# A change to a kernel

A Trainium2 kernel in Tile. Each change is traced through the code before it is run; then its result is given, and at the end why.

## The inputs

From the reference program:

~~~python
D_MODEL = 1024
BATCH = 1
SEQ = 1024
DEPTH = 1
DEC_BATCH = 8
DEC_SEQ = 8
PAST_LEN = 8192
PAGE_SIZE = 128
EPS = 1e-6
POOL_WINDOWS = (2, 4, 8, 16)
N_POOL_GROUPS = len(POOL_WINDOWS)
D_POOL = D_MODEL // 2
POOL_GROUP = D_POOL // N_POOL_GROUPS
POOL_BUF = max(POOL_WINDOWS) - 1
SSM_EXPAND = 2
D_INNER = SSM_EXPAND * D_MODEL
HEAD_DIM = 64
N_HEADS = D_INNER // HEAD_DIM
N_BC_GROUPS = 4
HEADS_PER_GROUP = N_HEADS // N_BC_GROUPS
D_STATE = 128
CONV_W = 4
D_XBC = D_INNER + 2 * N_BC_GROUPS * D_STATE
CHUNK = 128
N_BRANCH = 2
SPLITS = (D_POOL, 2 * D_POOL, 2 * D_POOL + D_INNER, 2 * D_POOL + D_INNER + D_XBC,
          2 * D_POOL + D_INNER + D_XBC + N_HEADS)
IN_COLS = 2 * D_POOL + D_INNER + D_XBC + N_HEADS + N_BRANCH * D_MODEL
kernel_name = "pool_ssd_gated_hybrid_step"
_drawn_inputs = setup_inputs
def setup_inputs(seed: int = 0) -> dict:
    key = jax.random.key(seed)
    ks = jax.random.split(key, 24)
    nrm = lambda k, shape, s: jax.random.normal(k, shape, jnp.float32) * s
    dt0 = jnp.exp(jax.random.uniform(ks[13], (DEPTH, N_HEADS), jnp.float32, np.log(1e-3), np.log(1e-1)))
    return {
        "x_prompt": nrm(ks[0], (BATCH, SEQ, D_MODEL), 1.0),
        "x_sample": nrm(ks[1], (DEC_BATCH, DEC_SEQ, D_MODEL), 1.0),
        "state_pool": nrm(ks[2], (DEPTH, DEC_BATCH, POOL_BUF, D_POOL), 1.0),
        "state_conv": nrm(ks[3], (DEPTH, DEC_BATCH, CONV_W - 1, D_XBC), 1.0),
        "state_ssm": nrm(ks[4], (DEPTH, DEC_BATCH, N_HEADS, HEAD_DIM, D_STATE), 0.5),
        "c_prompt": nrm(ks[5], (BATCH, D_MODEL), 1.0),
        "c_sample": nrm(ks[6], (DEC_BATCH, D_MODEL), 1.0),
        "w_ada": nrm(ks[7], (DEPTH, D_MODEL, 3 * D_MODEL), 0.5 * D_MODEL ** -0.5),
        "b_ada": nrm(ks[8], (DEPTH, 3 * D_MODEL), 0.02),
        "norm_g": 1.0 + nrm(ks[9], (DEPTH, D_MODEL), 0.05),
        "w_in": nrm(ks[10], (DEPTH, D_MODEL, IN_COLS), D_MODEL ** -0.5),
        "conv_w": nrm(ks[11], (DEPTH, CONV_W, D_XBC), CONV_W ** -0.5),
        "conv_b": nrm(ks[12], (DEPTH, D_XBC), 0.02),
        "dt_bias": dt0 + jnp.log(-jnp.expm1(-dt0)),
        "a_log": jnp.log(jax.random.uniform(ks[14], (DEPTH, N_HEADS), jnp.float32, 1.0, 16.0)),
        "d_skip": 1.0 + nrm(ks[15], (DEPTH, N_HEADS), 0.1),
        "ssm_norm_g": 1.0 + nrm(ks[16], (DEPTH, D_INNER), 0.05),
        "pool_w": nrm(ks[17], (DEPTH, N_POOL_GROUPS, POOL_GROUP, POOL_GROUP), POOL_GROUP ** -0.5),
        "pool_scale": 1.0 + nrm(ks[18], (DEPTH, D_POOL), 0.1),
        "w_pool_out": nrm(ks[19], (DEPTH, D_POOL, D_MODEL), D_POOL ** -0.5),
        "w_ssm_out": nrm(ks[20], (DEPTH, D_INNER, D_MODEL), D_INNER ** -0.5),
        "w_o": nrm(ks[21], (DEPTH, D_MODEL, D_MODEL), D_MODEL ** -0.5),
        "final_g": 1.0 + nrm(ks[22], (D_MODEL,), 0.05),
    }
def setup_inputs(seed=0):
    import zlib
    import numpy as np
    out = dict(_drawn_inputs(seed))
    spreads = {}
    factors = {'d_skip': 8.0, 'ssm_norm_g': 7.011, 'pool_scale': 5.987}
    for name, (base, spread) in spreads.items():
        noise = np.random.default_rng([zlib.crc32(name.encode()), seed]).standard_normal(out[name].shape)
        drawn = base * np.exp(spread * noise) if base else spread * noise
        out[name] = __import__('jax').numpy.asarray(drawn.astype(out[name].dtype))
    for name, factor in factors.items():
        out[name] = (out[name] * factor).astype(out[name].dtype)
    return out
~~~

## The kernel

This version passes the check below. Parts that the changes do not touch are left out, as marked.

~~~python
from contextlib import ExitStack
import concourse.bass as bass
import concourse.tile as tile
from concourse import mybir
from concourse.masks import make_identity
from concourse._compat import with_exitstack
F32 = mybir.dt.float32
F32R = mybir.dt.float32r
AF = mybir.ActivationFunctionType
ALU = mybir.AluOpType
PSUM = bass.MemoryType.PSUM
# ... lines 12 to 17 stand in the diff
KT = D // P
SEQ = 1024
NB = 8
NS = 64
T = SEQ + NS
DI = 2048
NH = 32
NG = 4
DP = 512
DX = 3072
CH = 128
NC = SEQ // CH
EPS = 1e-6
C_UP, C_ZP, C_Z, C_X, C_DT, C_G = 0, 512, 1024, 3072, 6144, 6176
BLK = ((0, 384), (384, 384), (768, 320))
# ... lines 33 to 40 left out
):
    nc = tc.nc
    uid = [0]
    def nm(s):
        uid[0] += 1
        return f"{s}_{uid[0]}"
    cp = ctx.enter_context(tc.tile_pool(name="cp", bufs=1))
    hp = ctx.enter_context(tc.tile_pool(name="hp", bufs=16))
    gp = ctx.enter_context(tc.tile_pool(name="gp", bufs=13))
    wp = ctx.enter_context(tc.tile_pool(name="wp", bufs=3))
    sm = ctx.enter_context(tc.tile_pool(name="sm", bufs=2))
    dr = ctx.enter_context(tc.tile_pool(name="dr", bufs=1, space=DRAM))
    psA = ctx.enter_context(tc.tile_pool(name="psA", bufs=3, space=PSUM))
    psB = ctx.enter_context(tc.tile_pool(name="psB", bufs=5, space=PSUM))
    sp_cm = tc.tile_pool(name="sp", bufs=2)
    sp = sp_cm.__enter__()
    def G(shape, dt=F32):
        return gp.tile(shape, dt, tag="G", name=nm("G"))
    def H(shape, dt=F32R):
        return hp.tile(shape, dt, tag="H", name=nm("H"))
    def R(shape=(P, T), dt=F32):
        return sp.tile(list(shape), dt, tag="rp", name=nm("rp"), bufs=3)
    def PB():
        return psB.tile([P, 512], F32, tag="ps", name=nm("ps"))
    def PA():
        return psA.tile([P, 512], F32, tag="mm", name=nm("mm"))
    def const(shape, name, dt=F32):
        return cp.tile(shape, dt, tag=name, name=name)
    load = nc.sync.dma_start
    store_ = nc.scalar.dma_start
    mm = nc.tensor.matmul
    act = nc.scalar.activation
    V = nc.vector
    ident = const([P, P], "ident")
# ... lines 75 to 90 left out
    eps = const([P, 1], "eps")
# ... lines 92 to 98 left out
    va = sp.tile([120, P], F32, tag="va", name="va", bufs=2)
    vb = sp.tile([44, P], F32, tag="va", name="vb", bufs=2)
# ... lines 101 to 103 left out
    store_(vb[40:44, :], pool_scale[0].rearrange("(m p) -> m p", p=P))
    act(c9, c9, AF.Silu)
    scT = const([P, KT, NB + 1], "scT")
    scs = const([P, KT, 2, NB + 1], "scs", F32R)
    ps = PB()
    for k in range(KT):
        nc.tensor.transpose(ps[:, k * 9:k * 9 + 9], c9[:, k * P:(k + 1) * P], ident[:9, :9])
    V.tensor_copy(scT, ps[:, :72].rearrange("p (k b) -> p k b", b=9))
    V.tensor_copy(scs[:, :, 0, :], scT)
    V.tensor_tensor(scs[:, :, 1, :], scT, scs[:, :, 0, :].bitcast(F32), ALU.subtract)
    vT = const([P, 44], "vT")
    ps = PB()
    nc.tensor.transpose(ps[:, :44], vb, ident[:44, :44])
# ... lines 117 to 148 stand in the diff
        pv = ps[:, :144].rearrange("p (j a b) -> p j a b", a=2, b=9)
        mh_ = md[:, 8 * half:8 * half + 8, :]
        V.tensor_tensor(mh_, pv[:, :, 0, :], vT[:, 8 * half:8 * half + 8].unsqueeze(2).to_broadcast([P, 8, 9]), ALU.add)
# ... lines 152 to 199 stand in the diff
            ps = PA()
            for k in range(nk):
                hi, lo = w[k // 4]
                a, b = hi[:, k % 4, :ncols], lo[:, k % 4, :ncols]
                mm(ps[:ncols, :n], a, rh[k][:, o:o + n], start=(k == 0), stop=False)
                mm(ps[:ncols, :n], a, rl[k][:, o:o + n], start=False, stop=False)
                mm(ps[:ncols, :n], b, rh[k][:, o:o + n], start=False, stop=(k == nk - 1))
            with tc.high_priority(PRI):
# ... lines 208 to 215 stand in the diff
        load(dtb[:, 0:1], dt_bias[0].rearrange("(h o) -> h o", o=1))
        for hh in range(2):
            load(Dv[64 * hh:64 * hh + 64, :], d_skip[0].rearrange("(m h) -> h m", h=2)[hh].partition_broadcast(64),
                 allow_slow_non_contiguous=True)
# ... lines 220 to 225 stand in the diff
    acs_d = dr.tile([NH, T], F32, tag="acs_d", name="acs_d")
    E_d = dr.tile([NH, T], F32, tag="E_d", name="E_d")
    dtT = sp.tile([P, 9, NH], F32, tag="dtT", name="dtT", bufs=1)
    acT = sp.tile([P, 9, NH], F32, tag="acT", name="acT", bufs=1)
    wdT = sp.tile([P, 9, NH], F32, tag="wdT", name="wdT", bufs=1)
    wd3 = sp.tile([96, 2, NH], F32, tag="wd3", name="wd3", bufs=1)
    blk3 = sp.tile([96, 4], F32, tag="blk3", name="blk3", bufs=1)
# ... lines 233 to 240 stand in the diff
        F = 9 * NH
        ps = PB()
        V.memset(ps[NS:, 8 * NH:F], 0.0)
        for c in range(9):
            n = P if c < 8 else NS
            nc.tensor.transpose(ps[:n, c * NH:(c + 1) * NH], s[:, c * P:c * P + n], ident[:NH, :NH])
        def tmp(tag, bufs):
            return sp.tile([P, 512], F32, tag=tag, name=nm(tag), bufs=bufs)[:, :F]
        x = tmp("xd", 2)
        V.tensor_copy(x, ps[:, :F])
        r, e, q, s2, p = tmp("xd", 2), tmp("xw", 1), tmp("h0", 2), tmp("h0", 2), tmp("hT", 1)
        V.tensor_scalar(r, x, 0.0, None, ALU.max)
        act(e, x, AF.Abs)
# ... lines 254 to 267 left out
            act(A, A, AF.Exp)
        a = q
        V.scalar_tensor_tensor(a.rearrange("p (c h) -> p c h", h=NH), dtT, -1.0,
                               A.unsqueeze(1).to_broadcast([P, 9, NH]), ALU.mult, ALU.mult)
        pa = PB()
        mm(pa[:, :256], mask, a[:, :256], start=True, stop=True)
        mm(pa[:NS, 256:F], maskS.rearrange("p b i -> p (b i)"), a[:NS, 256:F], start=True, stop=True)
        pt = PB()
        mm(pt[:, :256], ones, a[:, :256], start=True, stop=True)
        mm(pt[:NS, 256:F], blkS, a[:NS, 256:F], start=True, stop=True)
        ac = acT.rearrange("p c h -> p (c h)")
        wd = wdT.rearrange("p c h -> p (c h)")
        for n, f in ((P, slice(0, 256)), (NS, slice(256, F))):
# ... lines 281 to 291 stand in the diff
            cs = range(c0, min(c0 + 4, 9))
            n = sum(P if c < 8 else NS for c in cs)
            ps = PB()
            for c in cs:
                m = P if c < 8 else NS
# ... lines 297 to 314 stand in the diff
            def done(o, n, ps):
                e = min(o + n, SEQ) - o
                act(up[:, 15 + o:15 + o + e], ps[:, :e], AF.Copy)
                if e < n:
                    act(us[:, :, 15:23], ps[:, e:n].rearrange("p (b t) -> p b t", t=8), AF.Copy)
            yield done
            V.memset(up[:, 0:15], 0.0)
            ps = PB()
            nc.tensor.transpose(ps[:, :120], stp, ident[:120, :120])
            V.tensor_copy(us[:, :, 0:15], ps[:, :120].rearrange("p (b t) -> p b t", t=15))
            u64 = sp.tile([P, NB, 8], F32, tag="hT", name=nm("u64"), bufs=1)
            nc.gpsimd.tensor_copy(u64, us[:, :, 15:23])
            ps = PB()
            nc.tensor.transpose(ps[:15, :P], up[:, SEQ:SEQ + 15], ident)
            nc.tensor.transpose(ps[:NS, P:2 * P], u64.rearrange("p b t -> p (b t)"), ident)
            o15 = sp.tile([NS, 2, P], F32, tag="xw", name=nm("o15"), bufs=1)
# ... lines 331 to 340 left out
                bv = sp.tile([P, NB, 23], F32, tag="hst", name=nm("bv"))
# ... lines 342 to 345 left out
            d = G([P, T])
            V.scalar_tensor_tensor(d[:, :SEQ], a[:, 15:], 1.0 / wn, up[:, 15:], ALU.mult, ALU.subtract)
            e = sm.tile([P, 15], F32, tag="edge", name=nm("edge"), bufs=1)
            V.tensor_tensor(e[:, :wn - 1], a[:, 15:15 + wn - 1], rc[:, :wn - 1], ALU.mult)
            V.tensor_tensor(d[:, :wn - 1], e[:, :wn - 1], up[:, 15:15 + wn - 1], ALU.subtract)
            V.scalar_tensor_tensor(d[:, SEQ:].rearrange("p (b t) -> p b t", t=8), av[:, :, 15:], 1.0 / wn,
                                   us[:, :, 15:], ALU.mult, ALU.subtract)
            y = G([P, T])
            for o, n in BLK:
                ps = PB()
                mm(ps[:, :n], pwt[:, gi, :], d[:, o:o + n], start=True, stop=True)
                act(y[:, o:o + n], ps[:, :n], AF.Copy, scale=pscl[:, gi:gi + 1])
            yp_[gi] = y
# ... lines 359 to 365 stand in the diff
            y = yp_[gi]
            V.tensor_tensor(y, y, sz, ALU.mult)
            hi, lo = G([P, T], F32R), G([P, T], F32R)
            act(hi, y, AF.Copy)
            V.tensor_tensor(lo, y, hi.bitcast(F32), ALU.subtract)
            ph_[gi], pl_[gi] = hi, lo
        return run
    def projected(f):
        def run(w):
            it = f(w)
            done = next(it)
            proj(w, done)
            for _ in it:
# ... lines 379 to 393 stand in the diff
            pass
    gs_d = [dr.tile([P, T], F32, tag=f"gs{m}", name=f"gs{m}") for m in range(8)]
    m1_d = [dr.tile([P, T], F32, tag=f"m1{m}", name=f"m1{m}") for m in range(8)]
    P_d = [dr.tile([P, T], F32, tag=f"P{m}", name=f"P{m}") for m in range(8)]
    def P_unit(m):
        def run(w):
            pt = G([P, T])
            def done(o, n, ps):
                act(pt[:, o:o + n], ps[:, :n], AF.Copy)
            gemm(w, ph_, pl_, 4, done)
            store_(P_d[m], pt)
        return run
    def gpool_unit(m):
        def run(w):
            pt = R()
            load(pt, P_d[m])
            sg = G([P, T])
            def done(o, n, ps):
                act(sg[:, o:o + n], ps[:, :n], AF.Sigmoid)
                nc.gpsimd.tensor_tensor(pt[:, o:o + n], pt[:, o:o + n], sg[:, o:o + n], ALU.mult)
            proj(w, done)
            store_(m1_d[m], pt)
        return run
    def gssm_unit(m):
        def run(w):
            sg = G([P, T])
            def done(o, n, ps):
                act(sg[:, o:o + n], ps[:, :n], AF.Sigmoid)
            proj(w, done)
# ... lines 423 to 440 stand in the diff
            rp = R([P, 3 + SEQ])
            rsm = sm.tile([P, NB, 11], F32, tag="rsm", name=nm("rsm"), bufs=2)
            V.memset(rp[:, 0:3], 0.0)
            stc = sm.tile([24, P], F32, tag="stc", name=nm("stc"), bufs=2)
            load(stc, state_conv[0, :, :, mc * P:(mc + 1) * P].rearrange("b t c -> (b t) c"))
            ps = PB()
            nc.tensor.transpose(ps[:, :24], stc, ident[:24, :24])
            act(rsm[:, :, 0:3], ps[:, :24].rearrange("p (b t) -> p b t", t=3), AF.Copy)
            def done(o, n, ps):
                e = min(o + n, SEQ) - o
                act(rp[:, 3 + o:3 + o + e], ps[:, :e], AF.Copy)
                if e < n:
                    act(rsm[:, :, 3:11], ps[:, e:n].rearrange("p (b t) -> p b t", t=8), AF.Copy)
            proj(w, done)
            t27 = sm.tile([P, 27], F32, tag="t27", name=nm("t27"), bufs=2)
            nc.gpsimd.tensor_copy(t27[:, 0:3], rp[:, SEQ:SEQ + 3])
            nc.gpsimd.tensor_copy(t27[:, 3:27].rearrange("p (b t) -> p b t", t=3), rsm[:, :, 8:11])
            ps = PB()
            nc.tensor.transpose(ps[:27, :P], t27, ident)
            o27 = sm.tile([27, P], F32, tag="o27", name=nm("o27"), bufs=2)
            act(o27, ps[:27, :P], AF.Copy)
            store_(new_conv_p[0, 0, :, mc * P:(mc + 1) * P], o27[0:3])
            store_(new_conv_s[0, :, :, mc * P:(mc + 1) * P], o27[3:27])
            d = G([P, T])
            dv = d[:, SEQ:].rearrange("p (b t) -> p b t", t=8)
            V.tensor_scalar(d[:, :SEQ], rp[:, 0:SEQ], cvT[:, mc:mc + 1], cvT[:, 96 + mc:97 + mc], ALU.mult, ALU.add)
            V.tensor_scalar(dv, rsm[:, :, 0:8], cvT[:, mc:mc + 1], cvT[:, 96 + mc:97 + mc], ALU.mult, ALU.add)
            for k in range(1, 4):
                cw = cvT[:, 24 * k + mc:24 * k + mc + 1]
                V.scalar_tensor_tensor(d[:, :SEQ], rp[:, k:k + SEQ], cw, d[:, :SEQ], ALU.mult, ALU.add)
                V.scalar_tensor_tensor(dv, rsm[:, :, k:k + 8], cw, dv, ALU.mult, ALU.add)
            act(d, d, AF.Silu)
            store(d)
        return run
    xt_ = [None] * 16
# ... lines 476 to 480 left out
    hst = [None] * NG
    def ssd_chunk(g, c):
        S = P if c < NC else NS
        o = c * P
        Bf, Cf = Bt_[g], Ct_[g]
        dec = sp.tile([P, 8, P], F32, tag="dec", name=nm("dec"))
        load(dec[:S, :, :S], acs_d[8 * g:8 * g + 8, o:o + S].partition_broadcast(S))
        if c > 0:
            E2 = sp.tile([P, 4, P], F32, tag="E2", name=nm("E2"))
            for hh in range(2):
                load(E2[64 * hh:64 * hh + 64, :, :S],
                     E_d[8 * g:8 * g + 8, o:o + S].rearrange("(q h) t -> h q t", h=2)[hh].partition_broadcast(64))
        px = PB()
        for q in range(4):
            nc.tensor.transpose(px[:S, q * P:(q + 1) * P], xt_[4 * g + q][:, o:o + S], ident)
        pxv = px[:S].rearrange("p (h d) -> p h d", d=64)
        xd = sp.tile([P, 8, 64], F32, tag="xd", name=nm("xd"))
        V.tensor_tensor(xd[:S], pxv, dtT[:S, c, 8 * g:8 * g + 8].unsqueeze(2).to_broadcast([S, 8, 64]), ALU.mult)
        if c < NC:
            xw = sp.tile([P, 8, 64], F32, tag="xw", name=nm("xw"), bufs=1)
            nc.gpsimd.tensor_tensor(xw, xd, wdT[:, c, 8 * g:8 * g + 8].unsqueeze(2).to_broadcast([P, 8, 64]), ALU.mult)
# ... lines 502 to 509 stand in the diff
        V.tensor_tensor(cb[:S, :S], pc[:S, :S],
                        mask[:S, :S] if c < NC else maskS.rearrange("p b i -> p (b i)"), ALU.mult)
        for h in range(8):
            V.tensor_scalar(dec[:S, h, :S], dec[:S, h, :S], acT[:S, c, 8 * g + h:8 * g + h + 1], 0.0,
                            ALU.subtract, ALU.min)
        act(dec[:S, :, :S], dec[:S, :, :S], AF.Exp)
        V.tensor_tensor(dec[:S, :, :S], dec[:S, :, :S], cb[:S, :S].unsqueeze(1).to_broadcast([S, 8, S]), ALU.mult)
        pi = PB()
        for h in range(8):
            q, hh = divmod(h, 2)
            mm(pi[64 * hh:64 * hh + 64, q * S:(q + 1) * S], xd[:S, h, :], dec[:S, h, :S], start=True, stop=True)
        if c == NC:
            pn = PB()
            rep = R([P, 5, 2, 3, 32])
            for q in range(5):
                src = xt_[4 * g + q] if q < 4 else Bf
                nc.gpsimd.tensor_copy(rep[:, q], src[:, o:o + S].rearrange("p (a i) -> p a i", i=32)
                                      .unsqueeze(2).to_broadcast([P, 2, 3, 32]))
            for hf in range(2):
                px = PB()
                for q in range(4):
                    nc.tensor.transpose(px[:96, q * P:(q + 1) * P], rep[:, q, hf].rearrange("p a i -> p (a i)"), ident)
                pb = PB()
                nc.tensor.transpose(pb[:96, :P], rep[:, 4, hf].rearrange("p a i -> p (a i)"), ident)
                xs = sp.tile([P, 8, 64], F32, tag="xw", name=nm("xs"), bufs=1)
                V.tensor_tensor(xs[:96], px[:96].rearrange("p (h d) -> p h d", d=64),
                                wd3[:, hf, 8 * g:8 * g + 8].unsqueeze(2).to_broadcast([96, 8, 64]), ALU.mult)
                xh = sp.tile([P, 512], F32R, tag="yt", name=nm("xh"), bufs=1)
# ... lines 538 to 540 left out
                bx = sp.tile([P, P], F32R, tag="bt", name=nm("bx"))
                act(bx[:96], pb[:96, :P], AF.Copy)
                V.tensor_tensor(bx[32:64], pb[32:64, :P], bx[32:64].bitcast(F32), ALU.subtract)
                Bb = sp.tile([P, 4, P], F32R, tag="dec", name=nm("Bb"))
                V.tensor_tensor(Bb[:96], bx[:96].bitcast(F32).unsqueeze(1).to_broadcast([96, 4, P]),
                                blk3.unsqueeze(2).to_broadcast([96, 4, P]), ALU.mult)
                for q in range(4):
                    if q % 2 == 0:
                        yield
                    h0 = sp.tile([P, 4, P], F32, tag="h0", name=nm("h0"), bufs=2)
# ... lines 551 to 555 left out
                    hT = sp.tile([P, 512], F32, tag="hT", name=nm("hT"), bufs=1)
# ... lines 557 to 561 left out
                    pu = PB()
# ... lines 563 to 568 left out
        elif c > 0:
            pn = PB()
            for q in range(4):
                mm(pn[:, q * S:(q + 1) * S], hst[g][:, q * P:(q + 1) * P], Cf[:, o:o + S], start=True, stop=True)
        if c > 0:
            t = sp.tile([P, 4, P], F32, tag="yt", name=nm("yt"), bufs=1)
            V.tensor_tensor(t[:, :, :S], pn[:, :4 * S].rearrange("p (q i) -> p q i", i=S), E2[:, :, :S], ALU.mult)
            V.tensor_tensor(t[:, :, :S], pi[:, :4 * S].rearrange("p (q i) -> p q i", i=S), t[:, :, :S], ALU.add)
            ysrc = [t[:, q, :S] for q in range(4)]
        else:
            ysrc = [pi[:, q * S:(q + 1) * S] for q in range(4)]
        for q in range(4):
            xm = xt_[4 * g + q][:, o:o + S]
# ... lines 582 to 588 stand in the diff
            else:
                nc.gpsimd.tensor_tensor(hn.rearrange("p (h d) -> p h d", d=64), hst[g].rearrange("p (h d) -> p h d", d=64),
                                Elb[:, c, 8 * g:8 * g + 8].unsqueeze(2).to_broadcast([P, 8, 64]), ALU.mult)
                V.tensor_tensor(hn, hn, pu, ALU.add)
            hst[g] = hn
            if c == NC - 1:
                pt = PB()
                for q in range(4):
                    nc.tensor.transpose(pt[:, q * P:(q + 1) * P], hn[:, q * P:(q + 1) * P], ident)
                fo = sp.tile([P, 4, P], F32, tag="h0", name=nm("fo"), bufs=2)
                act(fo, pt.rearrange("p (q n) -> p q n", n=P), AF.Copy)
                store_(new_ssm_p[0, 0, 8 * g:8 * g + 8].rearrange("(q h) p n -> (h p) q n", h=2), fo)
    SPILL = (0, 1)
    mpool = []
    def M(shape=(P, T), dt=F32):
        return mpool[0].tile(list(shape), dt, tag="m", name=nm("m"))
    y_d = {m: dr.tile([P, T], F32, tag=f"y{m}", name=f"y{m}") for g in SPILL for m in range(4 * g, 4 * g + 4)}
    def spill(g):
        if g in SPILL:
# ... lines 608 to 615 stand in the diff
            if y is None:
                y = R()
# ... lines 618 to 624 stand in the diff
                act(sq_acc, y, AF.Square)
# ... lines 626 to 631 stand in the diff
    def Pu(m):
        return (lambda: prep(w_pool_out[0, :, m * P:(m + 1) * P], 4), P_unit(m))
    def gpo(m):
        return (wcols(C_G + m * P), gpool_unit(m))
    def gss(m):
        return (wcols(C_G + D + m * P), gssm_unit(m))
    def zt(m):
        return (wcols(C_Z + m * P), z_unit(m))
    def group(g):
        o = []
        for q in range(4):
            mc = 4 * g + q
            o.append((wcols(C_X + mc * P), conv_unit(mc, put(xt_, mc))))
        o.append((wcols(C_X + (16 + g) * P), conv_unit(16 + g, put(Bt_, g))))
        o.append((wcols(C_X + (20 + g) * P), conv_unit(20 + g, put(Ct_, g))))
        return o
    def plain(f):
        return (None, lambda w: f())
    def ssd_list(g):
        l = []
        for c in (0, 1, 2, 3, 8, 4, 5, 6, 7):
            it = ssd_chunk(g, c)
            l += [plain(lambda it=it: next(it, None))] * (5 if c == NC else 1)
        l.append(plain(lambda: spill(g)))
        return l
    def weave(main, side):
        out, j = [], 0
        for i, u in enumerate(main):
            out.append(u)
            e = (i + 1) * len(side) // len(main)
            out += side[j:e]
            j = e
        return out
# ... lines 665 to 681 stand in the diff
    units += weave(gt[10:16] + group(3), ssd_list(2))
# ... lines 683 to 694 stand in the diff
                nxt += 1
            done_w += 1
# ... lines 697 to 721 stand in the diff
        mt = M()
        load(mt, m1_d[m])
        pss = [PA() for _ in BLK]
        for k in KO:
            hi, lo = w[k // 4]
            a, b = hi[:, k % 4, :], lo[:, k % 4, :]
            for bi, (o, n) in enumerate(BLK):
# ... lines 729 to 739 stand in the diff
            c = slice(half * 512, half * 512 + 512)
            raw = wp.tile([P, 512], F32, tag="raw", name=nm("raw"), bufs=RAW)
            load(raw, w_o[0, k * P:(k + 1) * P, c])
# ... lines 743 to 753 stand in the diff
    load(fg, final_g.partition_broadcast(P))
    gp_ = M((P, D))
    load(gp_, gate_d[0:1, :].squeeze(0).partition_broadcast(P))
    gsm = M((P, D))
    for b in range(NB):
        load(gsm[8 * b:8 * b + 8, :], gate_d[b + 1:b + 2, :].squeeze(0).partition_broadcast(8))
    sso = const([P, 9], "sso")
    for i in range(9):
        n = P if i < 8 else NS
        xt = M((P, D))
        load(xt[:n], x_prompt[0, i * P:(i + 1) * P, :] if i < 8 else x_sample.rearrange("b t d -> (b t) d"))
        gt = gp_ if i < 8 else gsm
# ... lines 766 to 772 stand in the diff
                mm(ps[:n], mhk, wo[k][1][:, s], start=False, stop=False)
                mm(ps[:n], mlk, wo[k][0][:, s], start=False, stop=(k == 7))
            V.tensor_tensor(r[:n, s], ps[:n], gt[:n, s], ALU.mult)
        V.tensor_tensor(r[:n], r[:n], xt[:n], ALU.add)
        act(xt[:n], r[:n], AF.Square, accum_out=sso[:n, i:i + 1])
        act(sso[:n, i:i + 1], sso[:n, i:i + 1], AF.Sqrt, bias=eps[:n], scale=1.0 / D)
        V.reciprocal(sso[:n, i:i + 1], sso[:n, i:i + 1])
        V.scalar_tensor_tensor(r[:n], r[:n], sso[:n, i:i + 1], fg[:n], ALU.mult, ALU.mult)
        store_(y_prompt[0, i * P:(i + 1) * P, :] if i < 8 else y_sample.rearrange("b t d -> (b t) d"), r[:n])
_INS = ['x_prompt', 'x_sample', 'state_pool', 'state_conv', 'state_ssm', 'c_prompt', 'c_sample', 'w_ada', 'b_ada',
        'norm_g', 'w_in', 'conv_w', 'conv_b', 'dt_bias', 'a_log', 'd_skip', 'ssm_norm_g', 'pool_w', 'pool_scale',
        'w_pool_out', 'w_ssm_out', 'w_o', 'final_g']
# ... lines 785 to 787 left out
def kernel(**inputs):
# ... lines 789 to 793 left out
    for name in _INS:
        a = _np.ascontiguousarray(inputs[name])
        arrays[f"in_{name}"] = a
        args.append(nc.dram_tensor(f"in_{name}", a.shape, mybir.dt.from_np(a.dtype), kind="ExternalInput").ap())
    for i, (shape, dtype) in enumerate(_OUTS):
        dt = mybir.dt.from_np(_np.dtype(dtype))
        args.append(nc.dram_tensor(f"out_{i}", shape, dt, kind="ExternalOutput").ap())
# ... lines 801 to 804 left out
~~~

## The check

Each version is built for the chip and then run in the instruction-level simulator with its race detector on. The run must end, and the outputs must be finite and agree with the reference within bounds. A version can fail by a data race, a semaphore race, a deadlock, NaN or inf, wrong values, a read of memory that it has not written, or a refusal by the build. The simulator fills memory that was never written with NaN and refuses most reads of bytes that still belong to an earlier tile. Tile gives a tile its slot at its first write; tiles of one tag take their slots in the order in which the code first writes them, while other ready work may be reordered; a deadlock over slots is found when the kernel is built.

## Change 1, to the kernel above

~~~diff
--- before.py
+++ after.py
@@ -12,6 +12,10 @@
 DRAM = bass.MemoryType.DRAM
 PRI = 0
 RAW = 3
+FC = 1
+YPOOL = (13, 1, 5)
+YF = 3
+POOL_LO = (1, 4)
 TCKW = dict(schedule_with_timeline_sim=True)
 P = 128
 D = 1024
@@ -117,32 +121,91 @@
     V.tensor_copy(vT, ps[:, :44])
     V.tensor_scalar(vT[:, 8:16], vT[:, 8:16], 1.0, None, ALU.add)
     pscl = vT[:, 40:44]
-    pm = [PA(), PA(), PA(), PB()]
-    for k in range(KT):
-        for half in range(2):
-            wa = H([P, D], F32)
-            load(wa, w_ada[0, k * P:(k + 1) * P, half * D:(half + 1) * D])
-            hi = sp.tile([P, D], F32R, tag="dec", name=nm("ah"))
-            lo = R([P, D], F32R)
-            act(hi, wa, AF.Copy)
-            (nc.gpsimd if k % 3 == 2 and half else V).tensor_tensor(lo, wa, hi.bitcast(F32), ALU.subtract)
-            for q in range(2):
-                for ps_ in (hi, lo):
-                    mm(pm[2 * half + q][:18, :], scs[:, k].rearrange("p a b -> p (a b)"), ps_[:, q * 512:q * 512 + 512],
-                       start=(k == 0 and ps_ is hi), stop=(k == KT - 1 and ps_ is lo))
+    def prep(src, nk, ncols=P, first=0):
+        out = [None] * (nk // 4)
+        with tc.high_priority(PRI):
+          for k0 in [(k + first) % nk for k in range(0, nk, 4)]:
+            raw = wp.tile([P, 4, P], F32, tag="raw", name=nm("raw"), bufs=RAW)
+            load(raw[:, :, :ncols], src[k0 * P:(k0 + 4) * P, :].rearrange("(k p) c -> p k c", p=P))
+            hi = wp.tile([P, 4, P], F32R, tag="whi", name=nm("whi"), bufs=4)
+            lo = wp.tile([P, 4, P], F32R, tag="wlo", name=nm("wlo"), bufs=4)
+            act(hi[:, :, :ncols], raw[:, :, :ncols], AF.Copy)
+            nc.gpsimd.tensor_tensor(lo[:, :, :ncols], raw[:, :, :ncols], hi[:, :, :ncols].bitcast(F32), ALU.subtract)
+            out[k0 // 4] = (hi, lo)
+        return out
+    def wcols(c0, n=P):
+        return lambda: prep(w_in[0, :, c0:c0 + n], KT, n)
     xr = []
     ss = const([P, 9], "ss")
     rs = const([P, 9], "rs")
-    for i in range(9):
+    hh_ = [None] * KT
+    hl_ = [None] * KT
+    def x_load(i):
         n = P if i < 8 else NS
         xt = G([P, D])
         load(xt[:n], x_prompt[0, i * P:(i + 1) * P, :] if i < 8 else x_sample.rearrange("b t d -> (b t) d"))
         xr.append((xt, n))
+    def x_norm(g3):
+        for i in range(3 * g3, 3 * g3 + 3):
+            xt, n = xr[i]
+            sqj = G([P, D])
+            act(sqj[:n], xt[:n], AF.Square, accum_out=ss[:n, i:i + 1])
+            act(rs[:n, i:i + 1], ss[:n, i:i + 1], AF.Sqrt, bias=eps[:n], scale=1.0 / D)
+            V.reciprocal(rs[:n, i:i + 1], rs[:n, i:i + 1])
+            V.tensor_scalar(xt[:n], xt[:n], rs[:n, i:i + 1], None, ALU.mult)
+    def x_turn(g3, k):
+        px = PB()
+        c = 0
+        for i in range(3 * g3, 3 * g3 + 3):
+            xt, n = xr[i]
+            nc.tensor.transpose(px[:, c:c + n], xt[:n, k * P:(k + 1) * P], ident[:n, :n])
+            c += n
+        return px
+    for i in range(3):
+        x_load(i)
+    wraw = {}
+    for k in range(KT):
+        for half in range(2):
+            wraw[k, half] = H([P, D], F32)
+            load(wraw[k, half], w_ada[0, k * P:(k + 1) * P, half * D:(half + 1) * D])
+    x_norm(0)
+    x0 = []
+    for k in range(KT):
+        px = x_turn(0, k)
+        w = BLK[0][1]
+        tag = ("xd", "xd", "hst", "hst", "xw", "yt", "h0", "h0")[k]
+        x0.append(sp.tile([P, 512], F32, tag=tag, name=nm("x0"), bufs=1 if tag in ("xw", "yt") else 2))
+        if k % 2:
+            act(x0[k][:, :w], px[:, :w], AF.Copy)
+        else:
+            V.tensor_copy(x0[k][:, :w], px[:, :w])
+    pm = [PA(), PA(), PA(), PB()]
+    for k in range(KT):
+        for half in range(2):
+            raw = wraw[k, half]
+            sub = (nc.gpsimd if k in POOL_LO and half else V).tensor_tensor
+            if half:
+                parts = [(wp.tile([P, 512], F32R, tag="whi", name=nm("ah"), bufs=4),
+                          wp.tile([P, 512], F32R, tag="wlo", name=nm("al"), bufs=4), q * 512) for q in range(2)]
+            else:
+                parts = [(sp.tile([P, D], F32R, tag="dec", name=nm("ah")), R([P, D], F32R), 0)]
+            for hi, lo, c in parts:
+                w = hi.shape[1]
+                act(hi, raw[:, c:c + w], AF.Copy)
+                sub(lo, raw[:, c:c + w], hi.bitcast(F32), ALU.subtract)
+                for q in range(0, w, 512):
+                    j = 2 * half + (c + q) // 512
+                    for ps_ in (hi, lo):
+                        mm(pm[j][:18, :], scs[:, k].rearrange("p a b -> p (a b)"), ps_[:, q:q + 512],
+                           start=(k == 0 and ps_ is hi), stop=(k == KT - 1 and ps_ is lo))
+    w_first = [wcols(C_UP + 3 * P)(), wcols(C_ZP + 3 * P)()]
+    for i in range(3, 9):
+        x_load(i)
     md = const([P, 16, 9], "md")
     for half in range(2):
         m18 = G([18, D])
         V.tensor_copy(m18[:, 0:512], pm[2 * half][:18, :])
-        act(m18[:, 512:1024], pm[2 * half + 1][:18, :], AF.Copy)
+        m18_ins = act(m18[:, 512:1024], pm[2 * half + 1][:18, :], AF.Copy)
         ps = PB()
         for j in range(KT):
             nc.tensor.transpose(ps[:, j * 18:j * 18 + 18], m18[:, j * P:(j + 1) * P], ident[:18, :18])
@@ -152,48 +215,26 @@
         V.tensor_tensor(mh_, pv[:, :, 1, :], mh_, ALU.add)
         if half:
             V.tensor_tensor(mh_, mh_, vT[:, 16:24].unsqueeze(2).to_broadcast([P, 8, 9]), ALU.mult)
-    hh_ = [H([P, T]) for k in range(KT)]
-    hl_ = [H([P, T]) for k in range(KT)]
     def h_group(g3):
-        tiles = range(3 * g3, 3 * g3 + 3)
-        sqj = sp.tile([P, D], F32, tag="dec", name=nm("sqj"))
-        for i in tiles:
-            xt, n = xr[i]
-            act(sqj[:n], xt[:n], AF.Square, accum_out=ss[:n, i:i + 1])
-            act(rs[:n, i:i + 1], ss[:n, i:i + 1], AF.Sqrt, bias=eps[:n], scale=1.0 / D)
-            V.reciprocal(rs[:n, i:i + 1], rs[:n, i:i + 1])
-            V.tensor_scalar(xt[:n], xt[:n], rs[:n, i:i + 1], None, ALU.mult)
         o, w = BLK[g3]
         e = min(o + w, SEQ) - o
         for k in range(KT):
-            px = PB()
-            c = 0
-            for i in tiles:
-                xt, n = xr[i]
-                nc.tensor.transpose(px[:, c:c + n], xt[:n, k * P:(k + 1) * P], ident[:n, :n])
-                c += n
-            t = sp.tile([P, 512], F32, tag=("h0", "xd")[k % 2], name=nm("ht"))
-            V.tensor_scalar(t[:, :e], px[:, :e], md[:, 8 + k, 0:1], md[:, k, 0:1], ALU.mult, ALU.add)
+            if g3:
+                src = x_turn(g3, k)
+                t = sp.tile([P, 512], F32, tag=("h0", "xd")[k % 2], name=nm("ht"))
+            else:
+                src = t = x0[k]
+            V.tensor_scalar(t[:, :e], src[:, :e], md[:, 8 + k, 0:1], md[:, k, 0:1], ALU.mult, ALU.add)
             if e < w:
                 ts_ = t[:, e:w].rearrange("p (b i) -> p b i", i=8)
-                V.tensor_tensor(ts_, px[:, e:w].rearrange("p (b i) -> p b i", i=8),
+                V.tensor_tensor(ts_, src[:, e:w].rearrange("p (b i) -> p b i", i=8),
                                 md[:, 8 + k, 1:9].unsqueeze(2).to_broadcast([P, NB, 8]), ALU.mult)
                 V.tensor_tensor(ts_, ts_, md[:, k, 1:9].unsqueeze(2).to_broadcast([P, NB, 8]), ALU.add)
+            if hh_[k] is None:
+                hh_[k], hl_[k] = H([P, T]), H([P, T])
             act(hh_[k][:, o:o + w], t[:, :w], AF.Copy)
             (nc.gpsimd if k % 3 == 2 else V).tensor_tensor(
                 hl_[k][:, o:o + w], t[:, :w], hh_[k][:, o:o + w].bitcast(F32), ALU.subtract)
-    def prep(src, nk, ncols=P):
-        out = []
-        with tc.high_priority(PRI):
-          for k0 in range(0, nk, 4):
-            raw = wp.tile([P, 4, P], F32, tag="raw", name=nm("raw"), bufs=RAW)
-            load(raw[:, :, :ncols], src[k0 * P:(k0 + 4) * P, :].rearrange("(k p) c -> p k c", p=P))
-            hi = wp.tile([P, 4, P], F32R, tag="whi", name=nm("whi"), bufs=4)
-            lo = wp.tile([P, 4, P], F32R, tag="wlo", name=nm("wlo"), bufs=4)
-            act(hi[:, :, :ncols], raw[:, :, :ncols], AF.Copy)
-            nc.gpsimd.tensor_tensor(lo[:, :, :ncols], raw[:, :, :ncols], hi[:, :, :ncols].bitcast(F32), ALU.subtract)
-            out.append((hi, lo))
-        return out
     def gemm(w, rh, rl, nk, done, ncols=P, blocks=(0, 1, 2)):
         for bi in blocks:
             o, n = BLK[bi]
@@ -208,8 +249,6 @@
                 done(o, n, ps)
     def proj(w, done, ncols=P):
         gemm(w, hh_, hl_, KT, done, ncols)
-    def wcols(c0, n=P):
-        return lambda: prep(w_in[0, :, c0:c0 + n], KT, n)
     def late_loads():
         load(va[0:96, :], conv_w[0].rearrange("k (m p) -> (k m) p", p=P))
         load(va[96:120, :], conv_b[0].rearrange("(m p) -> m p", p=P))
@@ -220,6 +259,7 @@
         ps = PB()
         nc.tensor.transpose(ps[:, :120], va, ident[:120, :120])
         V.tensor_copy(cvT, ps[:, :120])
+    sq_acc = cp.tile([P, T], F32, tag="sqacc", name="sqacc")
     dtb = const([NH, 2], "dtb")
     Dv = const([P, 16], "Dv")
     cvT = sp.tile([P, 120], F32, tag="cvT", name="cvT", bufs=1)
@@ -233,8 +273,12 @@
     for rr in range(3):
         nc.gpsimd.tensor_copy(blk3[32 * rr:32 * rr + 32], blk[:32, 0:4])
     Elb = sp.tile([P, NC, NH], F32, tag="Elb", name="Elb", bufs=1)
+    h_group(0)
+    with tc.issue_after(m18_ins.ins):
+        x_norm(1)
+    x_norm(2)
     def dt_unit(w):
-        s = G([NH, T])
+        s = R([NH, T])
         def done(o, n, ps):
             act(s[:, o:o + n], ps[:NH, :n], AF.Identity, bias=dtb[:, 0:1])
         proj(w, done, NH)
@@ -281,11 +325,15 @@
             V.tensor_copy(ac[:n, f], pa[:n, f])
             V.tensor_tensor(wd[:n, f], pt[:n, f], ac[:n, f], ALU.subtract)
             act(wd[:n, f], wd[:n, f], AF.Exp)
+        sel3 = sp.tile([NS, 2, 3, 32], F32, tag="hst", name="sel3")
+        for hf in range(2):
+            nc.gpsimd.tensor_copy(sel3[:, hf], ident[:NS, 32 * hf:32 * hf + 32].unsqueeze(1).to_broadcast([NS, 3, 32]))
         wdt = tmp("yt", 1)[:NS, :NH]
         V.tensor_tensor(wdt, wdT[:NS, 8, :], dtT[:NS, 8, :], ALU.mult)
+        ps = PB()
         for hf in range(2):
-            for rr in range(3):
-                store_(wd3[32 * rr:32 * rr + 32, hf, :], wdt[32 * hf:32 * hf + 32, :])
+            mm(ps[:96, hf * NH:(hf + 1) * NH], sel3[:, hf].rearrange("p r i -> p (r i)"), wdt, start=True, stop=True)
+        V.tensor_copy(wd3.rearrange("p a h -> p (a h)"), ps[:96, :2 * NH])
         act(Elb.rearrange("p c h -> p (c h)"), pt[:, :256], AF.Exp)
         at = s
         for c0 in range(0, 9, 4):
@@ -297,18 +345,17 @@
                 nc.tensor.transpose(ps[:NH, (c - c0) * P:(c - c0) * P + m], acT[:m, c, :], ident[:m, :m])
             V.tensor_copy(at[:, c0 * P:c0 * P + n], ps[:NH, :n])
         store_(acs_d, at)
-        E = G([NH, T])
+        E = sq_acc[:NH]
         act(E, at, AF.Exp)
         store_(E_d, E)
     pwt = sp.tile([P, 4, P], F32, tag="E2", name="pwt")
     def pool_loads():
-        load(pwt, pool_w[0].rearrange("g c d -> c g d"))
         load(new_pool_s[0, :, 0:7, :], state_pool[0, :, 8:15, :])
     ph_, pl_, yp_ = [None] * 4, [None] * 4, [None] * 4
     def u_unit(gi, pj=None):
         def run(w):
             L = gi + 1
-            up = G([P, 15 + SEQ])
+            up = R([P, 15 + SEQ])
             us = sp.tile([P, NB, 23], F32, tag="yt", name=nm("us"), bufs=1)
             stp = sm.tile([120, P], F32, tag="stc", name=nm("stp"), bufs=2)
             load(stp, state_pool[0, :, :, gi * P:(gi + 1) * P].rearrange("b t c -> (b t) c"))
@@ -359,7 +406,7 @@
         return run
     def zp_unit(gi):
         def run(w):
-            sz = G([P, T])
+            sz = R()
             def done(o, n, ps):
                 act(sz[:, o:o + n], ps[:, :n], AF.Silu)
             yield done
@@ -379,15 +426,17 @@
                 pass
         return run
     def first_unit(w):
-        it = u_unit(0)(None)
+        it = u_unit(3)(None)
         done = next(it)
-        its = zp_unit(0)(None)
+        its = zp_unit(3)(None)
         done2 = next(its)
         pend_w = [(w[0], done), (w[1], done2)]
         for bi in range(3):
-            h_group(bi)
+            if bi:
+                h_group(bi)
             for wt, dn in pend_w:
                 gemm(wt, hh_, hl_, KT, dn, blocks=(bi,))
+        load(pwt, pool_w[0].rearrange("g c d -> c g d"))
         for x in it:
             pass
         for x in its:
@@ -423,18 +472,41 @@
             store_(gs_d[m], sg)
         return run
     gate_d = dr.tile([NB + 1, D], F32, tag="gate_d", name="gate_d")
-    def gate_unit():
-        pg = [PB(), PB()]
-        for k in range(KT):
-            wg = G([P, D])
-            load(wg, w_ada[0, k * P:(k + 1) * P, 2 * D:3 * D])
+    gate_r = dr.tile([2 * NB + 2, D], F32, tag="gate_r", name="gate_r")
+    pg = []
+    def gate_w(k):
+        out = []
+        for half in range(2):
+            raw = wp.tile([P, 512], F32, tag="raw", name=nm("raw"), bufs=RAW)
+            load(raw, w_ada[0, k * P:(k + 1) * P, 2 * D + half * 512:2 * D + half * 512 + 512])
+            hi = wp.tile([P, 512], F32R, tag="whi", name=nm("whi"), bufs=4)
+            lo = wp.tile([P, 512], F32R, tag="wlo", name=nm("wlo"), bufs=4)
+            act(hi, raw, AF.Copy)
+            nc.gpsimd.tensor_tensor(lo, raw, hi.bitcast(F32), ALU.subtract)
+            out.append((hi, lo))
+        return out
+    def gate_part(k):
+        def run(w):
+            if k == 0:
+                pg.extend([PB(), PB()])
+            a = scs[:, k].rearrange("p a b -> p (a b)")
             for half in range(2):
-                mm(pg[half][:9, :], scT[:, k, :], wg[:, half * 512:half * 512 + 512], start=(k == 0), stop=(k == KT - 1))
-        bg = G([NB + 1, D])
+                mm(pg[half][:18, :], a, w[half][0], start=(k == 0), stop=False)
+                mm(pg[half][:18, :], a, w[half][1], start=False, stop=(k == KT - 1))
+            if k == KT - 1:
+                gate_end()
+        return (lambda: gate_w(k), run)
+    def gate_end():
+        g18 = G([2 * NB + 2, D])
+        for half in range(2):
+            act(g18[:, half * 512:half * 512 + 512], pg[half][:18, :], AF.Copy)
+        store_(gate_r, g18)
+        bg, ga, gb = G([NB + 1, D]), G([NB + 1, D]), G([NB + 1, D])
         load(bg, b_ada[0, 2 * D:3 * D].partition_broadcast(NB + 1))
-        for half in range(2):
-            s = slice(half * 512, half * 512 + 512)
-            V.tensor_tensor(bg[:, s], bg[:, s], pg[half][:9, :], ALU.add)
+        load(ga, gate_r[0:NB + 1, :])
+        load(gb, gate_r[NB + 1:2 * NB + 2, :])
+        nc.gpsimd.tensor_tensor(ga, ga, gb, ALU.add)
+        nc.gpsimd.tensor_tensor(bg, bg, ga, ALU.add)
         store_(gate_d, bg)
     def conv_unit(mc, store):
         def run(w):
@@ -502,8 +574,15 @@
         if c < NC:
             pb = PB()
             nc.tensor.transpose(pb[:S, :P], Bf[:, o:o + S], ident)
-            bt = sp.tile([P, P], F32, tag="bt", name=nm("bt"))
-            act(bt[:S], pb[:S, :P], AF.Copy)
+            bth = sp.tile([P, P], F32R, tag="bt", name=nm("bth"))
+            btl = sp.tile([P, P], F32R, tag="va", name=nm("btl"), bufs=2)
+            act(bth, pb[:, :P], AF.Copy)
+            V.tensor_tensor(btl, pb[:, :P], bth.bitcast(F32), ALU.subtract)
+            xh_ = sp.tile([P, 512], F32R, tag="hT", name=nm("xwh"), bufs=1)
+            xl_ = sp.tile([P, 512], F32R, tag="h0", name=nm("xwl"), bufs=2)
+            xwf = xw.rearrange("p h d -> p (h d)")
+            act(xh_, xwf, AF.Copy)
+            nc.gpsimd.tensor_tensor(xl_, xwf, xh_.bitcast(F32), ALU.subtract)
         pc = PB()
         mm(pc[:S, :S], Bf[:, o:o + S], Cf[:, o:o + S], start=True, stop=True)
         cb = sp.tile([P, P], F32, tag="cb", name=nm("cb"))
@@ -582,7 +661,9 @@
             V.scalar_tensor_tensor(xm, xm, Dv[:, 4 * g + q:4 * g + q + 1], ysrc[q], ALU.mult, ALU.add)
         if c < NC:
             pu = PB()
-            mm(pu, bt, xw.rearrange("p h d -> p (h d)"), start=True, stop=True)
+            mm(pu, bth, xh_, start=True, stop=False)
+            mm(pu, btl, xh_, start=False, stop=False)
+            mm(pu, bth, xl_, start=False, stop=True)
             hn = sp.tile([P, 512], F32, tag="hst", name=nm("hst"))
             if c == 0:
                 act(hn, pu, AF.Copy)
@@ -608,8 +689,8 @@
             for m in range(4 * g, 4 * g + 4):
                 store_(y_d[m], xt_[m])
                 xt_[m] = None
-    sq_acc = cp.tile([P, T], F32, tag="sqacc", name="sqacc")
     v_d = {m: dr.tile([P, T], F32, tag=f"v{m}", name=f"v{m}") for m in y_d}
+    last = [None]
     def z_unit(m):
         def run(w):
             y = xt_[m]
@@ -618,7 +699,7 @@
                 load(y, y_d[m])
             sz = G([P, T])
             def done(o, n, ps):
-                act(sz[:, o:o + n], ps[:, :n], AF.Silu)
+                last[0] = act(sz[:, o:o + n], ps[:, :n], AF.Silu)
             proj(w, done)
             V.tensor_tensor(y, y, sz, ALU.mult)
             if m == 0:
@@ -626,6 +707,8 @@
             else:
                 act(sz, y, AF.Square)
                 nc.gpsimd.tensor_tensor(sq_acc, sq_acc, sz, ALU.add)
+            if m in YPOOL:
+                nc.gpsimd.tensor_scalar(y, y, vT[:, 24 + m:25 + m], None, ALU.mult)
             if m in v_d:
                 store_(v_d[m], y)
         return run
@@ -665,17 +748,19 @@
     def close_sp():
         sp_cm.__exit__(None, None, None)
         mpool.append(ctx.enter_context(tc.tile_pool(name="mp", bufs=12)))
-    units = [plain(pool_loads), (lambda: [wcols(C_UP)(), wcols(C_ZP)()], first_unit)]
-    for gi in range(1, 4):
+    units = [(lambda: w_first, first_unit), plain(pool_loads)]
+    for gi in (2, 1, 0):
         units.append((wcols(C_UP + gi * P), projected(u_unit(gi))))
         units.append((wcols(C_ZP + gi * P), projected(zp_unit(gi))))
+        if gi == 2:
+            units.append(plain(late_loads))
         if gi == 1:
-            units.append(plain(late_loads))
-        if gi == 2:
             units.append((wcols(C_DT, NH), dt_unit))
-    units += [Pu(m) for m in range(8)]
-    units += group(0)
-    units.append(plain(gate_unit))
+    g0 = group(0)
+    units += g0[:FC]
+    for m in range(8):
+        units += [Pu(m), gate_part(m)]
+    units += g0[FC:]
     gt = [gpo(m) for m in range(8)] + [gss(m) for m in range(8)]
     units += weave(gt[0:5] + group(1), ssd_list(0))
     units += weave(gt[5:10] + group(2), ssd_list(1))
@@ -683,12 +768,16 @@
     units += weave([zt(m) for m in range(12)], ssd_list(3))
     units.append(plain(close_sp))
     units += [zt(m) for m in range(12, 16)]
+    def wso(m):
+        return prep(w_ssm_out[0, :, m * P:(m + 1) * P], 16, first=8)
     AHEAD = 1
     pend = {}
     widx = [i for i, u in enumerate(units) if u[0] is not None]
     nxt = 0
     done_w = 0
     for i, (pf, run) in enumerate(units):
+        if i == len(units) - 1:
+            ws = wso(0)
         if pf is not None:
             while nxt < len(widx) and nxt <= done_w + AHEAD:
                 pend[widx[nxt]] = units[widx[nxt]][0]()
@@ -697,25 +786,39 @@
             run(pend.pop(i))
         else:
             run(None)
+    yh, yl = [None] * 16, [None] * 16
+    KO = list(range(8, 16)) + list(range(8))
+    for m in v_d:
+        xt_[m] = M()
+        load(xt_[m], v_d[m])
+    def y_split(j):
+        m = KO[j]
+        hi, lo = H([P, T]), (M(dt=F32R) if m in (5, 6, 7) else G([P, T], F32R))
+        g = vT[:, 24 + m:25 + m]
+        if m in YPOOL:
+            act(hi, xt_[m], AF.Copy)
+            nc.gpsimd.tensor_tensor(lo, xt_[m], hi.bitcast(F32), ALU.subtract)
+        else:
+            act(hi, xt_[m], AF.Copy, scale=g)
+            V.scalar_tensor_tensor(lo, xt_[m], g, hi.bitcast(F32), ALU.mult, ALU.subtract)
+        yh[m], yl[m] = hi, lo
+    for j in range(YF):
+        y_split(j)
+    with tc.issue_after(last[0].ins):
+        for j in range(YF, 16):
+            y_split(j)
     rstd = sq_acc
     for o, n in BLK:
         ps = PB()
         mm(ps[:, :n], ones, sq_acc[:, o:o + n], start=True, stop=True)
         act(rstd[:, o:o + n], ps[:, :n], AF.Sqrt, bias=eps, scale=1.0 / DI)
-    V.reciprocal(rstd, rstd)
-    yh, yl = [None] * 16, [None] * 16
-    KO = list(range(8, 16)) + list(range(8))
-    for m in KO:
-        if m in v_d:
-            xt_[m] = M()
-            load(xt_[m], v_d[m])
-        hi, lo = H([P, T]), (M(dt=F32R) if m in (5, 6, 7) else G([P, T], F32R))
-        act(hi, xt_[m], AF.Copy, scale=vT[:, 24 + m:25 + m])
-        V.scalar_tensor_tensor(lo, xt_[m], vT[:, 24 + m:25 + m], hi.bitcast(F32), ALU.mult, ALU.subtract)
-        yh[m], yl[m] = hi, lo
+    for o in range(0, T, P):
+        V.reciprocal(rstd[:, o:min(o + P, T)], rstd[:, o:min(o + P, T)])
     ms = []
     for m in range(8):
-        w = prep(w_ssm_out[0, :, m * P:(m + 1) * P], 16)
+        if m:
+            ws = wso(m)
+        w = ws
         r = M()
         load(r, gs_d[m])
         nc.gpsimd.tensor_tensor(r, r, rstd, ALU.mult)
@@ -729,11 +832,16 @@
                 mm(pss[bi][:, :n], a, yh[k][:, o:o + n], start=(k == KO[0]), stop=False)
                 mm(pss[bi][:, :n], a, yl[k][:, o:o + n], start=False, stop=False)
                 mm(pss[bi][:, :n], b, yh[k][:, o:o + n], start=False, stop=(k == KO[-1]))
+        sv = M() if m < 7 else None
         for bi, (o, n) in enumerate(BLK):
-            V.tensor_tensor(r[:, o:o + n], pss[bi][:, :n], r[:, o:o + n], ALU.mult)
+            src = pss[bi][:, :n]
+            if m < 7:
+                src = sv[:, o:o + n]
+                act(src, pss[bi][:, :n], AF.Copy)
+            V.tensor_tensor(r[:, o:o + n], src, r[:, o:o + n], ALU.mult)
             V.tensor_tensor(mt[:, o:o + n], mt[:, o:o + n], r[:, o:o + n], ALU.add)
         ms.append(mt)
-    wo = []
+    wo, mh, ml = [], [], []
     for k in range(8):
         hi, lo = H([P, D]), (G([P, D], F32R) if k < 5 else M((P, D), F32R))
         for half in range(2):
@@ -743,11 +851,10 @@
             act(hi[:, c], raw, AF.Copy)
             V.tensor_tensor(lo[:, c], raw, hi[:, c].bitcast(F32), ALU.subtract)
         wo.append((hi, lo))
-    mh, ml = [], []
-    for k in range(8):
         hi, lo = H([P, T]), G([P, T], F32R)
-        act(hi, ms[k], AF.Copy)
-        V.tensor_tensor(lo, ms[k], hi.bitcast(F32), ALU.subtract)
+        for o, n in (BLK if k == 7 else ((0, T),)):
+            act(hi[:, o:o + n], ms[k][:, o:o + n], AF.Copy)
+            V.tensor_tensor(lo[:, o:o + n], ms[k][:, o:o + n], hi[:, o:o + n].bitcast(F32), ALU.subtract)
         mh.append(hi)
         ml.append(lo)
     fg = M((P, D))
@@ -766,7 +873,7 @@
         r = M((P, D))
         for half in range(2):
             s = slice(half * 512, half * 512 + 512)
-            ps = PA()
+            ps = PB()
             for k in range(8):
                 mhk, mlk = mh[k][:, i * P:i * P + n], ml[k][:, i * P:i * P + n]
                 mm(ps[:n], mhk, wo[k][0][:, s], start=(k == 0), stop=False)
~~~

### Trace

1. The diff in order.
   - New constants.
   - `prep` and `wcols` move up, with order `first` and storage `out[k0 // 4]`.
   - `x_norm` and `x_turn` replace part of `h_group`, and `x_load` the loop `for i in range(9)`. All 16 `wraw` tiles take tag H, and `x0` takes tags xd, hst, xw, yt, h0.
   - The ada split for half 1 goes through whi/wlo. `w_first` is made early.
   - `h_group(0)` runs before the units, and `issue_after` orders `x_norm(1)`.
   - `sq_acc` moves up and also holds E. `s`, `up` and `sz` move from G to R.
   - `wd3` comes from a matmul on `sel3`.
   - The `pwt` load moves. The gate is split into eight parts with `gate_r`.
   - The chunk state product becomes three F32R matmuls using tags bt, va, hT, h0.
   - `z_unit` pre-scales for YPOOL. Units are reordered, and `wso(0)` is early.
   - `y_split`, the chunked reciprocal, `sv`, the merged `wo`/`mh` loop and the final PB follow.

2. H slots: 16. Do `wraw` and `hh_`/`hl_` overlap? `wraw` makes 8*2 = 16 tiles, whose last reads are `act(hi, raw[:, c:c + w])` and `sub(lo, ...)`. `hh_[k], hl_[k] = H([P, T]), H([P, T])` is first reached in `h_group(0)`, after all the splits. No split waits on an `hh_` tile, so slots free in order.

3. G slots: 13. First writes run `c9`, xt0-2, three `sqj`, xt3-8 (13 in all), `m18`, a second `m18`, then six `sqj`. The two `m18` tiles need released slots, which `c9` and the first `sqj` tiles can give: `act(sqj...)` has finished with the latter. xt0-2 are freed by `x_turn(0, k)`. Closed.

4. Do the `x0` tiles survive to `h_group(0)`? Their eight tags are xd 2, hst 2, xw 1, yt 1, h0 2, each with exactly that many slots of 2048 bytes. Between fill and use the code writes dec, rp, whi, wlo, raw, G and H only. For g3 = 0, `e` = 384 = `w`, so only columns 0-383 are read, and those were copied. `h_group(2)` has w = 320, e = 256: tiles 6 and 7, then 64 columns of tile 8. Correct.

5. Ada accumulation. With half = 1, c = 512 and q = 0, `j` = 2 + 1 = 3; half = 0, q = 512 gives j = 1. Each `pm[j]` has its own bank, starts at k = 0 with hi and stops at k = 7 with lo. PSUM is 3 PA plus one PB, leaving 4 PB. `x_turn(0, k)` precedes it. Closed.

6. whi/wlo: 4 slots. `w_first` takes four; the loop then prefetches unit C_UP + 2P before `first_unit`. Its write must await readers later in the code, but a blocked write lets other ready work go ahead, and the readers need `hh_`, PA and R, not whi. The same holds for `wso(0)` before the last unit: zt(15) holds two tiles whose readers do not need wso's tiles. No cycle.

7. R slots: 3. In `first_unit`, `up` and `sz` are both live: two. In the later pool units `up` and `sz` live one after the other; `dt_unit` holds `s`. The window-sum tiles `a` are made in left-out lines 331-340, so their tag is not seen. The printed lines use two of three.

8. `pwt`: who writes it before `mm(ps[:, :n], pwt[:, gi, :], ...)`? The load now stands before `for x in it`, where the matmul runs. Later units read it only afterwards. `late_loads` follows gi = 2 and comes before `dt_unit` and every `conv_unit`, so `dtb` and `cvT` are written.

9. `wd3`: output row 32r + i is the sum over p of ident[p, 32hf + i] * wdt[p, h], which is wdt[32hf + i, h], as the removed stores gave. Does the second start damage the first product? The PSUM page in the Trainium skill says a first matmul clears bits, not data, and each product here is one matmul. Both operands start at partition 0 with 64 rows. `sel3` takes 768 bytes of a 2048-byte hst slot, and both halves are written. `pt`, `pa` and `ps` take three of five PB.

10. E in `sq_acc[:NH]`: stored to `E_d`, then `act(sq_acc, y, AF.Square)` at m = 0 covers all partitions. It is one tile, so the write-after-read is tracked.

11. Gate: `pg` holds two PB from part 0 to part 7, and only `P_unit`, which uses PA, comes between. Rows 0-8 multiply the high part and rows 9-17 the low part; `gate_end` adds them through `gate_r`. Reads at rows 0:9 and 9:18 cover 18. The additions on gpsimd touch SBUF only. Its four G tiles may wait for `ph_`/`pl_`, whose last readers, `P_unit(7)`, are already written.

12. `ssd_chunk`: in c < NC, S = 128, so full-tile writes are valid. `xh_` takes hT's one slot; chunk 8 runs between chunks 3 and 4, after chunk 3's `pu` has read it. `xl_` takes h0 of two; `fo` takes the other. `btl` uses tag va, 512 bytes, after `va` and `vb` are finished with. The three products form hi*hi, lo*hi and hi*lo into one bank, with start only first. The group opens and closes without another start in that bank.

13. YPOOL: for m in 1, 5, 13 the square is taken before `nc.gpsimd.tensor_scalar(y, y, vT...)`, and `y_split` then omits the scale. Spilled m = 1, 5 store after scaling. Others keep the scale. The norm statistic stays on unscaled y.

14. G at `y_split`: xt_8..15 hold 8; the lows grow as inputs are released, ending at 8 + 5 = 13. H needs `hh_` released by the last proj. Does `issue_after(last[0].ins)` form a ring? The last Silu needs only PA results, whose matmuls need no `yh`. The three earlier splits wait for released H slots, which those matmuls do not need.

15. M slots: 12. Loads 8 plus three lows = 11. At m = 6: three lows, seven `mt`, `r`, `sv` = 12. At m = 7: 3 + 8 + 1 = 12, and `sv` is None. Exact fit. Then `wo`/`mh`: H 16, G 5 + 8 = 13; the M lows for k = 5..7 can take the slots of the `ms` tiles that the splits for k = 0..4 release.

16. Order of `prep(..., first=8)`: k0 = 8, 12, 0, 4, stored at 2, 3, 0, 1; `w[k // 4]` for KO's 8 finds entry 2. Reciprocal pieces end at min(1152, 1088), covering T. Final PB: five banks, none otherwise held.

17. Weighed: no certain fault appears. The riskiest new access is the M pool at m = 6 and 7, closed by `sv = M() if m < 7 else None`; next is the R tag in `first_unit`, where the printed lines need two of three and the window tiles are unseen. The forecast is a pass.

Verdict before the run: it passes the check (chance of passing: 83 in 100).

### Result

The version passed the check.

## Why change 1 passed

A near version read memory that it had not written, or went out of bounds:

~~~text
RuntimeError: Attempt to read data for sbuf tensor pwt_566 (id: 153) accessed memory that's uninitialized
~~~

From that version to this one:

~~~diff
--- before.py
+++ after.py
@@ -351,5 +351,4 @@
     pwt = sp.tile([P, 4, P], F32, tag="E2", name="pwt")
     def pool_loads():
-        load(pwt, pool_w[0].rearrange("g c d -> c g d"))
         load(new_pool_s[0, :, 0:7, :], state_pool[0, :, 8:15, :])
     ph_, pl_, yp_ = [None] * 4, [None] * 4, [None] * 4
@@ -438,4 +437,5 @@
             for wt, dn in pend_w:
                 gemm(wt, hh_, hl_, KT, dn, blocks=(bi,))
+        load(pwt, pool_w[0].rearrange("g c d -> c g d"))
         for x in it:
             pass
~~~

The place that broke in the near version is the first write of `pwt`. The new unit list is `units = [(lambda: w_first, first_unit), plain(pool_loads)]`, so `first_unit` is traced before `pool_loads`. `first_unit` also resumes `u_unit(3)` through `for x in it`, and that body runs `mm(ps[:, :n], pwt[:, gi, :], d[:, o:o + n], start=True, stop=True)` for group 3.

The near version kept the load of `pwt` inside `pool_loads`. The first matmuls on it were therefore traced before any write, and no dependency could point at a later load. The message names exactly that tensor: `pwt_566` "accessed memory that's uninitialized".

In this version `load(pwt, pool_w[0].rearrange("g c d -> c g d"))` stands just before `for x in it`. The write is recorded first, and Tile makes each matmul wait for it. The later `u_unit` calls read the same filled tile.

The rule that decides the case comes from the stated check and the message: bytes must be written before a matmul reads them as an operand. Tile orders accesses as the code traces them, so it cannot supply a write that comes later.

The M pool, which the trace ranked riskiest, closes by count. It needs three lows, seven `mt`, `r` and `sv` at m = 6, which is 12 of 12. At m = 7 it needs 3 + 8 + 1, because `sv` is `None` there.

The trace in hindsight. The forecast was right. Step 8 decided the place that broke in the near version: it asked who writes `pwt` before the matmul and found the moved load. Step 17 ranked the M pool as riskiest instead, a ranking that the near run does not support.

Step 4 is false where it says the code "writes dec, rp, whi, wlo, raw, G and H only": `md` (pool `cp`) and `blk3` (its own tag in `sp`) are also written between the fill of `x0` and `h_group(0)`. Neither uses an `x0` tag, so its conclusion stands.

Step 7 rested on the left-out lines of the window sums for the R tag. The pass settles that doubt, and also the slot questions of steps 6, 14 and 15, for the build and simulator. Behaviour on a chip was not run.

To carry over. When units are reordered and a load sits in a separate unit from its readers, check that the load is traced before the first reader, including readers reached by resuming a generator inside an earlier unit.
